# A change to a kernel

A Trainium2 kernel in raw Bass. Each change is traced through the code before it is run; then its result is given, and at the end why.

## The inputs

From the reference program:

~~~python
D_MODEL = 1024
BATCH = 1
SEQ = 256
DEPTH = 2
D_FF = 2816
RWKV_HEADS = 8
RWKV_HEAD_DIM = 64
RWKV_WIDTH = RWKV_HEADS * RWKV_HEAD_DIM
RWKV_DECAY_RANK = 32
RWKV_A_RANK = 32
RWKV_GATE_RANK = 96
MLSTM_HEADS = 4
MLSTM_HEAD_DIM = 128
MLSTM_WIDTH = MLSTM_HEADS * MLSTM_HEAD_DIM
MLSTM_CONV = 4
MLSTM_CHUNK = 128
RWKV_COLS = 3 * RWKV_WIDTH + RWKV_DECAY_RANK + RWKV_A_RANK + RWKV_GATE_RANK
MLSTM_COLS = 4 * MLSTM_WIDTH + 2 * MLSTM_HEADS
GATE_COLS = 2 * D_MODEL
N_IN = RWKV_COLS + MLSTM_COLS + GATE_COLS
RMS_EPS = 1e-6
RWKV_GN_EPS = 64e-5
MLSTM_NORM_EPS = 1e-5
L2_EPS = 1e-12
kernel_name = 'hybrid_rwkv7_mlstm_macaron_adaln'
~~~

The reference program's inputs, by name, type and shape:

~~~text
x: float32 [1, 256, 1024]
c: float32 [1, 1024]
ada_w: float32 [2, 1024, 9216]
ada_b: float32 [2, 9216]
norm_g: float32 [2, 3, 1024]
ffn_w_in: float32 [2, 2, 1024, 5632]
ffn_w_out: float32 [2, 2, 2816, 1024]
mix_w_in: float32 [2, 1024, 5800]
rwkv_mu: float32 [2, 1696]
rwkv_w0: float32 [2, 512]
rwkv_w_up: float32 [2, 32, 512]
rwkv_a0: float32 [2, 512]
rwkv_a_up: float32 [2, 32, 512]
rwkv_g_up: float32 [2, 96, 512]
rwkv_k_k: float32 [2, 512]
rwkv_k_a: float32 [2, 512]
rwkv_r_k: float32 [2, 8, 64]
rwkv_ln_g: float32 [2, 512]
rwkv_ln_b: float32 [2, 512]
mlstm_conv_w: float32 [2, 4, 1024]
mlstm_conv_b: float32 [2, 1024]
mlstm_gate_b: float32 [2, 8]
mlstm_ln_g: float32 [2, 512]
branch_w_rwkv: float32 [2, 512, 1024]
branch_w_mlstm: float32 [2, 512, 1024]
mix_w_out: float32 [2, 1024, 1024]
final_g: float32 [1024]
~~~

## The kernel

This version passes the check below. Parts that the changes do not touch are left out, as marked.

~~~python
from contextlib import ExitStack
import numpy as np
import concourse.bass as bass
from concourse import mybir
F32 = mybir.dt.float32
ALU = mybir.AluOpType
ACT = mybir.ActivationFunctionType
AXX = mybir.AxisListType.X
P = 128
D = 1024
KT = D // P
T = 256
TT = T // P
DEPTH = 2
FF = 2816
NC = FF // P
SLOTS = 4
SLOT = 3 * D
ROUNDS = NC // SLOTS
TAIL = NC - ROUNDS * SLOTS
RW = 512
NH = 4
C_WA = 3 * RW
C_G = C_WA + 64
C_Q = C_G + 96
C_K = C_Q + 512
C_V = C_K + 512
C_O = C_V + 512
C_IF = C_O + 512
C_GR = C_IF + 8
C_GM = C_GR + D
PROJ = [
# ... lines 33 to 40 left out
N_PROJ = len(PROJ)
N_MERGE = KT
N_OUT = 4
N_MIX = N_PROJ + N_MERGE + N_OUT
USES = NC + N_MIX + NC
FILL = [3] * NC + [len(b) for b in PROJ] + [4] * N_MERGE + [1] * N_OUT + [3] * NC
SLOT_OF = [u % SLOTS for u in range(NC + N_MIX)] + [c % SLOTS for c in range(NC)]
assert (NC + N_MIX) % SLOTS == 0
ADA_PRE = 8
ADA_WINDOW = 12
ADA_LAYER = 3 * ADA_WINDOW
DECAY = float(np.exp(-0.5))
RMS_EPS = 1e-6
GN_EPS = 64e-5
ML_EPS = 1e-5
L2_EPS = 1e-12
NEG = -1e30
R_ADA, R_NORM, ROWS_A = 0, 72, 96
RB_MU, RB_MUWA, RB_MUG, RB_W0, RB_A0, RB_KK, RB_KA, RB_RK, RB_LNG, RB_LNB = 0, 12, 13, 14, 18, 22, 26, 30, 34, 38
RB_CW, RB_CB, RB_MLG, RB_BI, RB_BF, ROWS_B = 42, 74, 82, 86, 87, 88
N_PARAM_DMAS = 20
class Steps:
    def __init__(self, name, numbers, sem):
        self.name, self.sem = name, sem
        self.known = numbers.get(name)
        self.numbers = numbers
        self.parts = [{"": 0}]
    def step(self, label=None):
        part = self.parts[-1]
        part[""] += 1
        if label is not None:
            assert label not in part, label
            part[label] = part[""]
        return self.sem, 1
    def next_part(self):
        self.parts.append({"": 0})
    def close(self):
        self.numbers[self.name] = self.parts
    def _value(self, l, n):
        if self.known is None:
            return self.sem, 1
        pre = self.known[0][""]
        if l is None:
            return self.sem, n
        if isinstance(l, str):
            return self.sem, pre + DEPTH * self.known[1][""] + n
        return self.sem, l * self.known[1][""] + (pre + n)
    def at(self, l, label):
        if self.known is None:
            return self.sem, 1
        return self._value(l, self.known[0 if l is None else 2 if isinstance(l, str) else 1][label])
    def last(self, l):
        return self._value(l, self.parts[-1][""])
def trunk(nc, numbers, x_in, c_in, ada_w, ada_b, norm_g, ffn_w_in, ffn_w_out, mix_w_in, rwkv_mu, rwkv_w0,
          rwkv_w_up, rwkv_a0, rwkv_a_up, rwkv_g_up, rwkv_k_k, rwkv_k_a, rwkv_r_k, rwkv_ln_g, rwkv_ln_b,
          conv_w, conv_b, gate_b, mlstm_ln_g, branch_r, branch_m, w_out, final_g, out):
    with ExitStack() as ctx:
        def sb(name, shape):
            return ctx.enter_context(nc.sbuf_tensor(name, shape, F32))
        def sem(name):
            return ctx.enter_context(nc.semaphore(name))
        def view(flat, *shape):
            names = "abcd"[:len(shape)]
            return flat.rearrange("p (" + " ".join(names) + ") -> p " + " ".join(names),
                                  **dict(zip(names, shape)))
        x = sb("x", [P, TT, D])
        xn = sb("xn", [P, TT, D])
        hT = sb("hT", [P, KT, T])
        ring = sb("ring", [P, SLOTS, SLOT])
        ada_stage = sb("ada_stage", [P, 2, KT, 256])
        ada_sum = sb("ada_sum", [P, 3 * D])
        gate_row = sb("gate_row", [P, D])
        shift_c = sb("shift_c", [P, KT])
        scale_c = sb("scale_c", [P, KT])
        cond = sb("cond", [P, KT])
        ss = sb("ss", [P, TT])
        rstd = sb("rstd", [P, TT])
# ... lines 118 to 131 left out
        reset = sb("reset", [P, T])
        eps = sb("eps", [P, 4])
        raw = sb("raw", [P, 12, T + 1])
        raw_wa = sb("raw_wa", [64, T + 1])
# ... lines 136 to 147 left out
        def carve(*shape):
            size = int(np.prod(shape))
            flat = arena[:, taken[0]:taken[0] + size]
            taken[0] += size
            assert taken[0] <= 16128, taken[0]
            return view(flat, *shape)
# ... lines 154 to 189 left out
        shift_tmp = view(xn[:, 0, 0:512], 2, T)
        y_tmp = view(arena[:, 1024:1536], 2, T)
        head_sq = arena[:, 12288:13312]
        branch_gates = view(arena[:, 0:1024], 2, 2, T)
        merged = view(xn[:, :, :].rearrange("p a b -> p (a b)"), KT, T)
        yn_r = xn[:, :, 0:512]
        yn_m = xn[:, :, 512:1024]
        ps = ctx.enter_context(nc.psum_tensor("ps", [P, 8, 512], F32))
        def quad(b):
            return view(ps[:, b, :], 4, P)
        def duo(b):
            return view(ps[:, b, :], 2, T)
        slot_full = [sem(f"slot_full{s}") for s in range(SLOTS)]
        slot_free = sem("slot_free")
        ada_full = [sem(f"ada_full{s}") for s in range(2)]
        ada_done = sem("ada_done")
        small_full = sem("small_full")
        params_full = sem("params_full")
        stored = sem("stored")
        gu_ready = sem("gu_ready")
        sil_ready = sem("sil_ready")
        hid_ready = sem("hid_ready")
        PE = Steps("pe_done", numbers, sem("pe_done"))
        DV = Steps("dve_done", numbers, sem("dve_done"))
        AC = Steps("act_done", numbers, sem("act_done"))
        PO = Steps("pool_done", numbers, sem("pool_done"))
        def landed(l, use):
            s = SLOT_OF[use]
            mine = [16 * FILL[u] * (SLOT_OF[u] == s) for u in range(USES)]
            return slot_full[s], l * sum(mine) + sum(mine[:use + 1])
        def landed_chunk(l, half, j, i):
            base = half * (NC + N_MIX)
            s, value = landed(l, base + i)
            return s, value + j * (16 * FILL[base])
# ... lines 224 to 229 left out
        def freed(l, use):
            return slot_free, l * USES + (use - back[use] + 1 + SLOTS)
        def y_done(l, name):
            if name == "mixer":
                return PE.at(l, "mixer Y")
            use = NC - 1 if name == "half 0" else USES - 1
            return slot_free, l * USES + (use + 1 + SLOTS)
        block = ctx.enter_context(nc.Block())
        @block.sync
        def _(sp):
            def chunk(l, half, col, slot, need):
                sp.wait_ge(slot_free, need)
                win = ffn_w_in[bass.ds(l, 1), half, :, :].rearrange("a (k p) (g n) -> p (a k) g n", p=P, g=2)
                for g in range(2):
                    sp.dma_start(view(ring[:, slot, 0:2048], 8, 2, P)[:, :, g, :], win[:, :, g, bass.ds(col, P)])\
                      .then_inc(slot_full[slot], 16)
                sp.dma_start(view(ring[:, slot, 2048:3072], 1, D),
                             ffn_w_out[bass.ds(l, 1), half, bass.ds(col, P), :].rearrange("a p n -> p a n"))\
                  .then_inc(slot_full[slot], 16)
            def ffn(l, half):
                base = half * (NC + N_MIX)
                for i in range(SLOTS):
                    chunk(l, half, i * P, i, freed(l, base + i)[1])
                with sp.Fori(1, ROUNDS) as j:
                    for i in range(SLOTS):
                        chunk(l, half, j * (SLOTS * P) + i * P, i,
                              l * USES + j * SLOTS + (base + i - SLOTS + 1 + SLOTS))
                for c in range(ROUNDS * SLOTS, NC):
                    chunk(l, half, c * P, c % SLOTS, freed(l, base + c)[1])
            sp.dma_start(rows_a[0:8, :], c_in.rearrange("a (k p) -> (a k) p", p=P)).then_inc(small_full, 16)
            sp.dma_start(x[:, :, :], x_in.rearrange("b (t p) d -> p (b t) d", p=P)).then_inc(small_full, 16)
            with sp.Fori(0, DEPTH) as l:
                ll = bass.ds(l, 1)
                ffn(l, 0)
                win = mix_w_in[ll, :, :].rearrange("a (k p) n -> p (a k) n", p=P)
                for b, pieces in enumerate(PROJ):
                    use = NC + b
                    slot, wide = SLOT_OF[use], sum(w for _, w in pieces)
                    sp.wait_ge(*freed(l, use))
                    dst = view(ring[:, slot, 0:8 * wide], 8, wide)
                    at = 0
                    for col, width in pieces:
                        sp.dma_start(dst[:, :, at:at + width], win[:, :, col:col + width])\
                          .then_inc(slot_full[slot], 16)
                        at += width
                for ct in range(KT):
                    use = NC + N_PROJ + ct
                    slot, cols = SLOT_OF[use], slice(ct * P, ct * P + P)
                    sp.wait_ge(*freed(l, use))
                    for n, (src, rows_) in enumerate((
                            (win[:, :, C_GR + ct * P:C_GR + ct * P + P], 8),
# ... lines 281 to 283 left out
                        at = (0, 1024, 2048, 2560)[n]
                        sp.dma_start(view(ring[:, slot, at:at + rows_ * P], rows_, P), src)\
                          .then_inc(slot_full[slot], 16)
                for n in range(N_OUT):
                    use = NC + N_PROJ + N_MERGE + n
                    slot = SLOT_OF[use]
                    sp.wait_ge(*freed(l, use))
                    sp.dma_start(view(ring[:, slot, 0:2048], 2, D),
                                 w_out[ll, n * 256:n * 256 + 256, :].rearrange("a (k p) n -> p (a k) n", p=P))\
                      .then_inc(slot_full[slot], 16)
                ffn(l, 1)
            sp.wait_ge(*DV.at(DEPTH - 1, "x updated by half 1"))
            sp.dma_start(gate_row[:, :], final_g.rearrange("(a n) -> a n", a=1).broadcast_to([P, D]))\
              .then_inc(small_full, 16)
            for t in range(TT):
                sp.wait_ge(*DV.at("end", f"out {t}"))
                sp.dma_start(out[0, t * P:t * P + P, :], xn[:, t, :]).then_inc(stored, 16)
            sp.wait_ge(stored, TT * 16)
        @block.gpsimd
        def _(po):
            def fill(tile, value, label=None):
                if PO.last(None)[1]:
                    po.wait_ge(*PO.last(None))
                po.memset(tile, value).then_inc(*PO.step(label))
            def keep(tile, op, base, pattern, cm, other, label=None):
                po.wait_ge(*PO.last(None))
                po.affine_select(out=tile, in_=tile, compare_op=op, fill=other, base=base,
                                 pattern=pattern, channel_multiplier=cm).then_inc(*PO.step(label))
            def unit(layer, col, s):
                po.dma_start(ada_stage[:, s, :, :],
                             ada_w[layer, :, bass.ds(col, 256)].rearrange("a (k p) n -> p (a k) n", p=P))\
                  .then_inc(ada_full[s], 16)
            unit(slice(0, 1), 0, 0)
            unit(slice(0, 1), 256, 1)
            fill(rows_b[:, :], 0.0)
            po.memset(cols_m[:, :], 0.0).then_inc(slot_free, SLOTS)
            fill(ident[:, :], 0.0)
            keep(ident[:, :], ALU.not_equal, 0, [[-1, P]], 1, 1.0, "ident")
            fill(ones[:, :], 1.0)
            for n, value in enumerate((RMS_EPS, GN_EPS, ML_EPS)):
                fill(eps[:, n:n + 1], value, "eps" if n == 2 else None)
            for u in range(2, ADA_PRE):
                po.wait_ge(ada_done, 8 * (u - 1))
                unit(slice(0, 1), 256 * u, u % 2)
            fill(raw[:, :, 0:1], 0.0)
            fill(up_wa[0:32, 1, :], 0.0)
            fill(up_wa[32:64, 0, :], 0.0)
            fill(raw_wa[:, 0:1], 0.0)
            fill(raw_g[:, 0:1], 0.0)
            fill(reset[:, :], 1.0)
            keep(view(reset[:, :], 4, 64), ALU.is_gt, 0, [[0, 4], [1, 64]], 0, 0.0)
            fill(headsum[:, :], 1.0)
            keep(headsum[:, 64:128], ALU.is_ge, -64, [[0, 64]], 1, 0.0)
            keep(headsum[:, 0:64], ALU.is_ge, 63, [[0, 64]], -1, 0.0)
            fill(ident2[:, :], 0.0)
            keep(ident2[:, :], ALU.not_equal, 0, [[-1, 64]], 1, 1.0)
            keep(ident2[:, :], ALU.not_equal, -64, [[-1, 64]], 1, 1.0)
            fill(neg_mask[:, :], 0.0)
            keep(neg_mask[:, :], ALU.is_ge, 0, [[1, P]], -1, NEG)
            def diagonal_blocks(tile, size):
                v = view(tile, P // size, size)
                keep(v, ALU.is_ge, 0, [[-size, P // size], [0, size]], 1, 0.0)
                keep(v, ALU.is_ge, size - 1, [[size, P // size], [0, size]], -1, 0.0)
# ... lines 347 to 354 left out
            for n in (2, 1):
                po.wait_ge(*PO.last(None))
                po.tensor_tensor(mask_n[:, n, :], mask_n[:, n, :], mask_n[:, n - 1, :], ALU.subtract)\
                  .then_inc(*PO.step("constants" if n == 1 else None))
            PO.next_part()
            with po.Fori(0, DEPTH) as l:
                sibling = po.snap(l * -1 + 1)
                for first, pairs, layer, col in ((0, 14, l, 2 * D), (28, 4, sibling, 0)):
                    with po.Fori(0, pairs) as j:
                        for s in range(2):
                            po.wait_ge(ada_done, l * (8 * ADA_LAYER) + j * 16 + 8 * (ADA_PRE + first + s - 1))
                            unit(bass.ds(layer, 1), j * 512 + (col + 256 * s), s)
            PO.close()
        @block.scalar
        def _(ac):
            def act(out_, in_, func, label=None, **kw):
                nc.scalar.activation(out_, in_, func, **kw).then_inc(*AC.step(label))
            def root_mean(l, name):
                for t in range(TT):
                    act(xn[:, t, :], x[:, t, :], ACT.Square, accum_out=ss[:, t:t + 1])
                ac.wait_ge(*AC.last(l))
                act(ss[:, :], ss[:, :], ACT.Sqrt, name + " root", scale=1.0 / D, bias=eps[:, 0:1])
            def modulated(l, name):
                ac.wait_ge(*DV.at(l, name + " columns"))
                for k in (0, 1, 4, 5):
                    ac.wait_ge(*PE.at(l, name + f" turned {k // 2}"))
                    act(hT[:, k, :], duo(4 + k // 2)[:, k % 2, :], ACT.Identity,
                        name + f" hT {k // 2}" if k % 2 else None,
                        scale=scale_c[:, k:k + 1], bias=shift_c[:, k:k + 1])
            def ffn(l, half):
                def silu(n, i):
                    ac.wait_ge(gu_ready, n + 1)
                    ac.wait_ge(hid_ready, n + 1)
                    nc.scalar.activation(sil[:, i % 2, :], ps[:, 4 + i % 2, 0:256], ACT.Silu).then_inc(sil_ready, 1)
                with ac.Fori(0, ROUNDS) as j:
                    for i in range(SLOTS):
                        silu(l * (2 * NC) + j * SLOTS + (half * NC + i), i)
                for i in range(ROUNDS * SLOTS, NC):
                    silu(l * (2 * NC) + (half * NC + i), i)
            ac.wait_ge(*PE.at(None, "c columns"))
            act(cond[:, :], ps[:, 4, 0:8], ACT.Silu, "cond")
            AC.next_part()
            ac.wait_ge(*PO.at(None, "constants"))
            ac.wait_ge(small_full, 32)
            with ac.Fori(0, DEPTH) as l:
                def rows(src):
                    return src.rearrange("a (r p) -> (a r) p", p=P)
                ll = bass.ds(l, 1)
                params = (
                    (rows_a[R_ADA:R_ADA + 72, :], rows(ada_b[ll, :])),
                    (rows_a[R_NORM:R_NORM + 24, :], norm_g[ll, :, :].rearrange("a n (r p) -> (a n r) p", p=P)),
                    (rows_b[RB_MU:RB_MU + 12, :], rows(rwkv_mu[ll, 0:C_WA])),
                    (rows_b[RB_MUWA:RB_MUWA + 1, 0:64], rwkv_mu[ll, C_WA:C_G]),
                    (rows_b[RB_MUG:RB_MUG + 1, 0:96], rwkv_mu[ll, C_G:C_Q]),
                    (rows_b[RB_W0:RB_W0 + 4, :], rows(rwkv_w0[ll, :])),
                    (rows_b[RB_A0:RB_A0 + 4, :], rows(rwkv_a0[ll, :])),
                    (rows_b[RB_KK:RB_KK + 4, :], rows(rwkv_k_k[ll, :])),
                    (rows_b[RB_KA:RB_KA + 4, :], rows(rwkv_k_a[ll, :])),
# ... lines 413 to 418 left out
                    (rows_b[RB_BI:RB_BI + 1, 0:4], gate_b[ll, 0:4]),
                    (rows_b[RB_BF:RB_BF + 1, 0:4], gate_b[ll, 4:8]),
                    (up_wa[0:32, 0, :], rwkv_w_up[ll, :, :].rearrange("a r n -> (a r) n")),
                    (up_wa[32:64, 1, :], rwkv_a_up[ll, :, :].rearrange("a r n -> (a r) n")),
                    (up_g[:, :], rwkv_g_up[ll, :, :].rearrange("a r n -> (a r) n")),
                )
                assert len(params) == N_PARAM_DMAS
                for dst, src in params:
                    ac.dma_start(dst, src).then_inc(params_full, 16)
                ac.wait_ge(*PE.at(l, "params"))
                act(par_a[:, 0:ROWS_A], ps[:, 4, 0:ROWS_A], ACT.Copy)
                act(par_b[:, 0:ROWS_B], ps[:, 4, 128:128 + ROWS_B], ACT.Copy, "params")
                root_mean(l, "norm 0")
                modulated(l, "norm 0")
                ffn(l, 0)
                ac.wait_ge(*DV.at(l, "x updated by half 0"))
                root_mean(l, "norm 1")
                modulated(l, "norm 1")
                for b in range(6):
                    ac.wait_ge(*PE.at(l, f"proj {b}"))
                    act(raw[:, 2 * b:2 * b + 2, 1:T + 1], duo(b), ACT.Copy, f"proj {b}")
                ac.wait_ge(*PE.at(l, "low rank"))
                act(raw_wa[:, 1:T + 1], ps[0:64, 6, 0:256], ACT.Copy)
                act(raw_g[:, 1:T + 1], ps[0:96, 6, 256:512], ACT.Copy, "low rank")
                li, fp, fa, lf, b_, c_, m_, nm, en, wg, im = range(11)
                R = rows_m[0:4]
                ac.wait_ge(*PE.at(l, "i f"))
                act(R[:, li, :], ps[0:4, 7, 0:256], ACT.Identity, bias=par_b[0:4, RB_BI:RB_BI + 1])
                act(R[:, fp, :], ps[0:4, 7, 256:512], ACT.Identity, "i f", bias=par_b[0:4, RB_BF:RB_BF + 1])
                ac.wait_ge(*AC.last(l))
                act(R[:, fa, :], R[:, fp, :], ACT.Abs)
# ... lines 450 to 472 left out
                for h in range(NH):
                    act(wk[:, h, :], quad(5)[:, h, :], ACT.Copy, "wk" if h == 3 else None,
                        scale=cols_m[:, 16 + h:17 + h])
                for b, bank in ((0, 5), (1, 4)):
                    ac.wait_ge(*PE.at(l, f"state {b}"))
                    act(c_aug[:, 2 * b:2 * b + 2, :], duo(bank)[:, :, 0:129], ACT.Copy, f"state {b}")
                ac.wait_ge(*DV.at(l, "m variance"))
                act(stat[:, 1, 0:8], stat[:, 1, 0:8], ACT.Sqrt, "m deviation", scale=1.0 / P, bias=eps[:, 2:3])
                for g in range(2):
                    for q in range(2):
                        p = 2 * g + q
                        ac.wait_ge(*(DV.at(l, f"prep {p - 1}") if q else
                                     DV.at(l, "y 0" if g else "y_m")))
                        ac.wait_ge(*PE.at(l, f"up {p}"))
                        act(sw, ps[:, 4, 0:256], ACT.Sigmoid, bias=par_b[:, RB_W0 + p:RB_W0 + p + 1])
# ... lines 488 to 508 left out
                    act(az[:, :, 64:128], view(ps[:, 6, :], 8, 64), ACT.Copy, f"z0 {g}")
                    def copy(label, dst, bank):
                        for n in range(2):
                            ac.wait_ge(*PE.at(l, f"{label} {g} {n}"))
                            act(dst(n), quad(3 * n + bank), ACT.Copy, f"{label} {g} {n}")
                    copy("p2t", lambda n: p2t[:, 4 * n:4 * n + 4, :], 1)
                    copy("p4t", lambda n: m_t[:, 4 * n:4 * n + 4, 0, :], 1)
# ... lines 516 to 523 left out
                ac.wait_ge(*DV.at(l, "r variance"))
                act(stat[:, 1, :], stat[:, 1, :], ACT.Sqrt, "r deviation", scale=1.0 / 64, bias=eps[:, 1:2])
                for ct in range(KT):
                    ac.wait_ge(*PE.at(l, f"gates {ct}"))
# ... lines 528 to 532 left out
                modulated(l, "norm 2")
                ffn(l, 1)
                ac.wait_ge(*DV.at(l, "x updated by half 1"))
                act(tiny[:, 3:4], tiny[:, 1:2], ACT.Copy)
            AC.next_part()
            root_mean("end", "final")
            AC.close()
        @block.vector
        def _(dv):
            V = nc.vector
            def link(l, ins, label=None):
                ins.then_inc(*DV.step(label))
                dv.wait_ge(*DV.last(l))
            def free(ins, label=None):
                ins.then_inc(*DV.step(label))
            def ada(before, u, ks, stage_full, col):
                s = u % 2
                if ks[0] == 0:
                    dv.wait_ge(ada_full[s], stage_full)
                dst = ada_sum[:, bass.ds(col, 256)]
                for k in ks:
                    if k == 0:
                        V.tensor_scalar(dst, ada_stage[:, s, 0, :], cond[:, 0:1], None, ALU.mult)\
                         .then_inc(ada_done, 1)
                    else:
                        dv.wait_ge(ada_done, before + k)
                        V.scalar_tensor_tensor(dst, ada_stage[:, s, k, :], cond[:, k:k + 1], dst,
                                               ALU.mult, ALU.add).then_inc(ada_done, 1)
            def ada_unit(l, window, u, ks=range(8)):
                n = ADA_PRE + window * ADA_WINDOW + u
                ada(l * (8 * ADA_LAYER) + 8 * n, n, ks, l * (8 * ADA_LAYER) + 16 * (n // 2 + 1), 256 * u)
            def norm(l, name, gain_rows, shift_rows, scale_rows):
                dv.wait_ge(*AC.at(l, name + " root"))
                link(l, V.reciprocal(rstd[:, :], ss[:, :]))
                for t in range(TT):
                    free(V.tensor_scalar(xn[:, t, :], x[:, t, :], rstd[:, t:t + 1], None, ALU.mult),
                         name + f" xn {t}")
                dv.wait_ge(*PE.at(l, name + " columns"))
                free(V.tensor_tensor(shift_c[:, :], ps[:, 3, 0:8], par_a[:, shift_rows:shift_rows + 8], ALU.add))
                link(l, V.tensor_tensor(scale_c[:, :], ps[:, 3, 8:16], par_a[:, scale_rows:scale_rows + 8], ALU.add))
                link(l, V.scalar_tensor_tensor(scale_c[:, :], scale_c[:, :], 1.0,
                                               par_a[:, gain_rows:gain_rows + 8], ALU.add, ALU.mult),
                     name + " columns")
                for k in (2, 3, 6, 7):
                    dv.wait_ge(*PE.at(l, name + f" turned {k // 2}"))
                    free(V.tensor_scalar(hT[:, k, :], duo(4 + k // 2)[:, k % 2, :], scale_c[:, k:k + 1],
                                         shift_c[:, k:k + 1], ALU.mult, ALU.add),
                         name + f" hT {k // 2}" if k % 2 else None)
            def residual(l, name, factor):
                for n in range(2):
                    dv.wait_ge(*PE.at(l, name + f" gate {n}"))
                    free(V.tensor_scalar(gate_row[:, n * 512:n * 512 + 512], ps[:, 6 + n, :], factor, factor,
                                         ALU.mult, ALU.add))
                dv.wait_ge(*y_done(l, name))
                dv.wait_ge(*DV.last(l))
                for t in range(TT):
                    for n in range(2):
                        cols = slice(n * 512, n * 512 + 512)
                        free(V.tensor_tensor(xn[:, t, cols], ps[:, 2 * t + n, :], gate_row[:, cols], ALU.mult),
                             name + " Y read" if t == n == 1 else None)
                dv.wait_ge(*DV.last(l))
                for t in range(TT):
                    free(V.tensor_tensor(x[:, t, :], x[:, t, :], xn[:, t, :], ALU.add),
                         "x updated by " + name if t else None)
                dv.wait_ge(*DV.last(l))
            def ffn(l, half):
                window = 2 * half
                base = half * (NC + N_MIX)
                def chunk(n, i, use):
                    dv.wait_ge(sil_ready, n + 1)
                    dv.wait_ge(slot_free, use - 2 + 1 + SLOTS)
                    V.tensor_tensor(hid[:, i % 2, :], sil[:, i % 2, :], ps[:, 4 + i % 2, 256:512], ALU.mult)\
                     .then_inc(hid_ready, 1)
                with dv.Fori(0, ROUNDS) as j:
                    for i in range(SLOTS):
                        chunk(l * (2 * NC) + j * SLOTS + (half * NC + i), i, l * USES + j * SLOTS + (base + i))
                        u = i // 2
                        n = ADA_PRE + window * ADA_WINDOW + u
                        ada(l * (8 * ADA_LAYER) + j * 16 + 8 * n, u, range(4 * (i % 2), 4 * (i % 2) + 4),
                            l * (8 * ADA_LAYER) + j * 16 + 16 * (n // 2 + 1), j * 512 + 256 * u)
                for i in range(ROUNDS * SLOTS, NC):
                    chunk(l * (2 * NC) + (half * NC + i), i, l * USES + (base + i))
                for u in range(2 * ROUNDS, ADA_WINDOW):
                    ada_unit(l, window, u)
            def head_norm(l, y4, groups, size, name):
                mean, var = stat[:, 0, 0:groups], stat[:, 1, 0:groups]
                def per_head(a):
                    return view(a, 2, groups // 2).unsqueeze(3).broadcast_to([P, 2, groups // 2, size])
                for t in range(2):
                    free(V.tensor_reduce(view(mean, 2, groups // 2)[:, t, :], y4[:, t], AXX, ALU.add))
                dv.wait_ge(*DV.last(l))
                link(l, V.tensor_scalar(mean, mean, 1.0 / size, None, ALU.mult))
                link(l, V.tensor_tensor(y4, y4, per_head(mean), ALU.subtract))
                sqv = head_sq[:, :].rearrange("p (a b c) -> p a b c", a=2, b=groups // 2)
                link(l, V.tensor_tensor(sqv, y4, y4, ALU.mult))
                for t in range(2):
                    free(V.tensor_reduce(view(var, 2, groups // 2)[:, t, :], sqv[:, t], AXX, ALU.add),
                         name + " variance" if t else None)
                dv.wait_ge(*AC.at(l, name + " deviation"))
                link(l, V.reciprocal(var, var))
                link(l, V.tensor_tensor(y4, y4, per_head(var), ALU.mult), name + " normed")
            dv.wait_ge(*AC.at(None, "cond"))
            for u in range(ADA_PRE):
                ada(8 * u, u, range(8), 16 * (u // 2 + 1), D + 256 * u)
            V.memset(stat[:, :, :], 0.0).then_inc(hid_ready, 2)
            DV.next_part()
            dv.wait_ge(hid_ready, 2)
            dv.wait_ge(*PO.at(None, "constants"))
            dv.wait_ge(small_full, 32)
            with dv.Fori(0, DEPTH) as l:
                dv.wait_ge(*AC.at(l, "params"))
                link(l, V.tensor_scalar(one_m_ka[:, :], par_b[:, RB_KA:RB_KA + 4], -1.0, 1.0, ALU.mult, ALU.add))
                norm(l, "norm 0", R_NORM, R_ADA, R_ADA + 8)
                ffn(l, 0)
                residual(l, "half 0", 0.5)
                norm(l, "norm 1", R_NORM + 8, R_ADA + 24, R_ADA + 32)
                dv.wait_ge(*PE.at(l, "norm 1 columns"))
                for u in range(0, 6):
                    ada_unit(l, 1, u)
                free(V.memset(v_aug[:, :, :, 128:129], 1.0))
                link(l, V.memset(conv_in[:, :, 0:3], 0.0))
                def shift(cur, prev, mu, dst, label, scratch):
                    link(l, V.tensor_tensor(scratch, prev, cur, ALU.subtract))
                    link(l, V.scalar_tensor_tensor(dst, scratch, mu, cur, ALU.mult, ALU.add), label)
                for i in range(12):
                    if i % 2 == 0:
                        dv.wait_ge(*AC.at(l, f"proj {i // 2}"))
                    shift(raw[:, i, 1:T + 1], raw[:, i, 0:T], par_b[:, RB_MU + i:RB_MU + i + 1],
                          raw[:, i, 1:T + 1], f"shifted {i}", shift_tmp[:, i % 2, :])
                dv.wait_ge(*AC.at(l, "low rank"))
                shift(raw_wa[:, 1:T + 1], raw_wa[:, 0:T], par_b[0:64, RB_MUWA:RB_MUWA + 1], low_wa[:, :], None,
                      shift_tmp[0:64, 0, :])
# ... lines 665 to 667 left out
                R = rows_m[0:4]
# ... lines 669 to 682 left out
                for i in range(8):
                    if i % 2 == 0:
                        dv.wait_ge(*AC.at(l, f"qk {i // 2}"))
                    def tap(w):
                        return par_b[:, RB_CW + 8 * w + i:RB_CW + 8 * w + i + 1]
                    link(l, V.tensor_scalar(qk[:, i, :], conv_in[:, i, 3:T + 3], tap(3),
                                            par_b[:, RB_CB + i:RB_CB + i + 1], ALU.mult, ALU.add))
                    for w in range(3):
                        link(l, V.scalar_tensor_tensor(qk[:, i, :], conv_in[:, i, w:w + T], tap(w), qk[:, i, :],
                                                       ALU.mult, ALU.add),
                             "convolved" if i == 7 and w == 2 else None)
                for t in range(TT):
                    dv.wait_ge(*PE.at(l, f"v {t}"))
# ... lines 696 to 699 left out
                for c in range(2):
                    for h in range(NH):
                        free(V.scalar_tensor_tensor(
                            e_t[:, 4 * c + h, :], duo(2 + h // 2)[:, h % 2, c * P:c * P + P],
                            cols_m[:, 4 * c + h:4 * c + h + 1], neg_mask[:, :], ALU.add, ALU.min),
                            "e args" if c == 1 and h == 3 else None)
                dv.wait_ge(*AC.at(l, "e"))
                scale = float(P) ** -0.5
# ... lines 708 to 722 left out
                for c in range(2):
                    free(V.tensor_tensor(ym4[:, c], num[:, 4 * c:4 * c + 4, 0:128],
                                         stat[:, 2, 4 * c:4 * c + 4].unsqueeze(2).broadcast_to([P, 4, P]),
                                         ALU.mult), "num read" if c else None)
                dv.wait_ge(*DV.last(l))
                head_norm(l, ym4, 8, P, "m")
                for h in range(NH):
                    dv.wait_ge(*PE.at(l, f"y_m {h // 2}"))
                    free(V.scalar_tensor_tensor(y_m[:, h, :], duo(h // 2)[:, h % 2, :],
                                                par_b[:, RB_MLG + h:RB_MLG + h + 1], sig_o[:, h, :],
                                                ALU.mult, ALU.mult), "y_m" if h == 3 else None)
                for g in range(2):
                    for q in range(2):
# ... lines 736 to 767 left out
                    for n in range(2):
                        dv.wait_ge(*PE.at(l, f"m_n {g} {n}"))
                        four = slice(4 * n, 4 * n + 4)
                        for m in range(3):
                            free(V.tensor_tensor(m_n[:, m, n::2, :], quad(4 + n),
                                                 mask_n[:, m:m + 1, :].broadcast_to([P, 4, P]), ALU.mult),
                                 f"m_n {g} {n}" if m == 2 else None)
                        free(V.tensor_tensor(xt[:, four, :], m_t[:, four, 0, :],
                                             ident[:, :].unsqueeze(1).broadcast_to([P, 4, P]), ALU.add),
                             f"xt 1 {g} {n}")
                    def evac(label, n, dst, bank):
                        dv.wait_ge(*PE.at(l, f"{label} {g} {n}"))
                        free(V.tensor_copy(dst, quad(3 * n + bank)), f"{label} {g} {n}")
                    def grow(label, n):
                        dv.wait_ge(*PE.at(l, f"{label} {g} {n}"))
                        four = xt[:, 4 * n:4 * n + 4, :]
                        free(V.tensor_tensor(four, four, quad(3 * n + 2), ALU.add), f"{label} {g} {n}")
# ... lines 785 to 797 left out
                    def by_chunk(a):
                        return a.rearrange("p (q c) n -> p c q n", q=2)
# ... lines 800 to 820 left out
                for p in range(4):
# ... lines 822 to 827 left out
                    free(V.tensor_tensor(y_r[:, p, :], scratch, duo(2 + p // 2)[:, p % 2, :], ALU.mult),
                         "y_r" if p == 3 else None)
                for ct in range(KT):
                    sg = branch_gates[:, ct % 2]
# ... lines 832 to 850 left out
        def _(pe):
            def mm(out_, lhsT, rhs, start=True, stop=True, **kw):
                return nc.tensor.matmul(out_, lhsT, rhs, start=start, stop=stop, **kw)
            def turn(out_, in_):
                n = in_.shape[0]
                return nc.tensor.transpose(out_, in_, ident[0:n, 0:n])
            def columns(l, name):
                for n in range(16):
                    last = mm(ps[:, 3, n:n + 1], ada_sum[:, D + n * P:D + n * P + P], ones[:, 0:1])
                last.then_inc(*PE.step(name + " columns"))
            def gate(l, name, rows_, owed=None):
                for n in range(2):
                    first = mm(ps[:, 6 + n, :], ones[:, 0:P], ada_sum[:, n * 512:n * 512 + 512])
                    if n == 0 and owed is not None:
                        first.then_inc(slot_free, 1)
                    for r in range(4):
                        row = R_ADA + rows_ + 4 * n + r
                        last = mm(ps[:, 6 + n, r * P:r * P + P], ident[0:ROWS_A, row:row + 1].broadcast_to([ROWS_A, P]),
                                  rows_a[0:ROWS_A, :], start=False, skip_group_check=True)
                    last.then_inc(*PE.step(name + f" gate {n}"))
            def turned(l, name):
                for k2 in range(4):
                    for k in (2 * k2, 2 * k2 + 1):
                        for t in range(TT):
                            pe.wait_ge(*DV.at(l, name + f" xn {t}"))
                            last = turn(duo(4 + k2)[:, k % 2, t * P:t * P + P], xn[:, t, k * P:k * P + P])
                    last.then_inc(*PE.step(name + f" turned {k2}"))
            def ffn(l, half, name):
                use0 = half * (NC + N_MIX)
                def up(n, i, full):
                    w = view(ring[:, i % SLOTS, 0:2048], 8, 2, P)
                    pe.wait_ge(*full)
                    pe.wait_ge(hid_ready, n + 1)
                    for g in range(2):
                        for k in range(KT):
                            last = mm(duo(4 + i % 2)[:, g, :], w[:, k, g, :], hT[:, k, :], start=(k == 0),
                                      stop=(k == KT - 1))
                    last.then_inc(gu_ready, 1)
                def down(n, i, first, over):
                    pe.wait_ge(hid_ready, n + 3)
                    for t in range(TT):
                        for m in range(2):
                            last = mm(ps[:, 2 * t + m, :], hid[:, i % 2, t * P:t * P + P],
                                      ring[:, i % SLOTS, 2048 + m * 512:2560 + m * 512], start=first, stop=over)
                    last.then_inc(slot_free, 1)
                n0 = half * NC
                up(l * (2 * NC) + n0, 0, landed(l, use0))
                up(l * (2 * NC) + (n0 + 1), 1, landed(l, use0 + 1))
                down(l * (2 * NC) + n0, 0, True, False)
                with pe.Fori(0, ROUNDS - 1) as j:
                    for i in range(1, SLOTS + 1):
                        s, value = landed(l, use0 + i + 1)
                        up(l * (2 * NC) + j * SLOTS + (n0 + i + 1), i + 1, (s, value + j * (16 * FILL[use0])))
                        down(l * (2 * NC) + j * SLOTS + (n0 + i), i, False, False)
                for c in range((ROUNDS - 1) * SLOTS + 1, NC):
                    if c + 1 < NC:
                        up(l * (2 * NC) + (n0 + c + 1), c + 1, landed(l, use0 + c + 1))
                    down(l * (2 * NC) + (n0 + c), c, False, c == NC - 1)
            def norm(l, name):
                columns(l, name)
                turned(l, name)
                for n in (0, 2):
                    pe.wait_ge(*AC.at(l, name + f" hT {n}"))
                for n in (1, 3):
                    pe.wait_ge(*DV.at(l, name + f" hT {n}"))
            def window_summed(l, window):
                pe.wait_ge(ada_done, l * (8 * ADA_LAYER) + 8 * (ADA_PRE + (window + 1) * ADA_WINDOW))
            pe.wait_ge(small_full, 32)
            pe.wait_ge(*PO.at(None, "ident"))
            turn(ps[:, 4, 0:8], rows_a[0:8, :]).then_inc(*PE.step("c columns"))
            pe.wait_ge(*PO.at(None, "constants"))
            PE.next_part()
            with pe.Fori(0, DEPTH) as l:
                pe.wait_ge(params_full, l * (16 * N_PARAM_DMAS) + 16 * N_PARAM_DMAS)
                turn(ps[:, 4, 0:ROWS_A], rows_a[0:ROWS_A, :])
                turn(ps[:, 4, 128:128 + ROWS_B], rows_b[0:ROWS_B, :]).then_inc(*PE.step("params"))
                pe.wait_ge(ada_done, l * (8 * ADA_LAYER) + 8 * ADA_PRE)
                pe.wait_ge(*AC.at(l, "params"))
                norm(l, "norm 0")
                ffn(l, 0, "half 0")
                window_summed(l, 0)
                gate(l, "half 0", R_ADA + 16)
                pe.wait_ge(*DV.at(l, "half 0 Y read"))
                norm(l, "norm 1")
                owed = [False]
                def block_of(b):
                    use = NC + b
                    pe.wait_ge(*landed(l, use))
                    wide = sum(w for _, w in PROJ[b])
                    return view(ring[:, SLOT_OF[use], 0:8 * wide], 8, wide)
                def product(out_, w, cols, tokens=None):
                    for k in range(KT):
                        if tokens is None:
                            last = mm(out_, w[:, k, cols], hT[:, k, :], start=(k == 0), stop=(k == KT - 1))
                        else:
                            last = mm(out_, hT[:, k, tokens], w[:, k, cols], start=(k == 0), stop=(k == KT - 1))
                        if k == 0 and owed[0]:
                            last.then_inc(slot_free, 1)
                            owed[0] = False
                    return last
# ... lines 951 to 999 left out
                R = rows_m[0:4]
                def head_rows(h):
                    return ident[0:4, h:h + 1].broadcast_to([4, P])
# ... lines 1003 to 1035 left out
                for i in range(8):
                    c, h = divmod(i, NH)
                    dst = ps[:, i // 2, (i % 2) * 256:(i % 2) * 256 + 129]
                    last = mm(dst, e_t[:, i, :], v_aug[:, c, h, :], stop=(c == 0))
                    if c:
                        last = mm(dst, q_in[:, h, :], c_aug[:, h, :], start=False)
                last.then_inc(*PE.step("num"))
                def r_up(p):
                    mm(ps[:, 4, 0:256], up_wa[:, 0, p * P:p * P + P], low_wa[:, :])
                    mm(ps[:, 4, 256:512], up_wa[:, 1, p * P:p * P + P], low_wa[:, :])\
                        .then_inc(*PE.step(f"up {p}"))
# ... lines 1047 to 1055 left out
                for g in range(2):
                    for q in range(2):
                        p = 2 * g + q
                        if p:
                            pe.wait_ge(*(AC.at(l, f"sigmoids {p - 1}") if q else DV.at(l, "y 0")))
                            r_up(p)
                        pe.wait_ge(*AC.at(l, f"kk squared {p}"))
# ... lines 1063 to 1096 left out
                    def batch(label, n, bank, lhsT, rhs, waits):
                        for w in waits:
                            pe.wait_ge(*w)
                        for i in range(4 * n, 4 * n + 4):
                            if rhs is None:
                                last = turn(quad(3 * n + bank)[:, i % 4, :], lhsT(i))
                            else:
                                last = mm(quad(3 * n + bank)[:, i % 4, :], lhsT(i), rhs(i))
                        last.then_inc(*PE.step(f"{label} {g} {n}"))
                    def of(tile):
                        return lambda i: tile[:, i, :]
# ... lines 1108 to 1139 left out
                    def chunks(i, t, first, end):
                        for c in range(max(2 * t, first), min(2 * t + 2, end)):
                            yield c, slice(64 * (c % 2), 64 * (c % 2) + 64)
# ... lines 1143 to 1154 left out
                    def state(q, c):
                        return h_s[:, 3 * q, :] if c == 1 else s_s[:, 2 * q + c - 2, :]
                    def y_of(i):
                        q, t, h = i // 4, i // 2 % 2, i % 2
                        return ps[:, 7 * h, (2 * t + q) * 64:(2 * t + q) * 64 + 64]
                    def y_local(some):
                        for i, q, t, hh in some:
                            mm(y_of(i), mrb(i), uz[:, i, 64:128], start=i < 2, skip_group_check=True)
                            mm(y_of(i), mrk(i), v_tm[:, q, t, hh], start=False, skip_group_check=True)
# ... lines 1164 to 1240 left out
_INS = ["x", "c", "ada_w", "ada_b", "norm_g", "ffn_w_in", "ffn_w_out", "mix_w_in", "rwkv_mu", "rwkv_w0",
# ... lines 1242 to 1244 left out
def kernel(**inputs):
# ... lines 1246 to 1249 left out
    for _ in range(2):
        nc = _bacc.Bacc("TRN2", target_bir_lowering=False, num_devices=1)
        args = [nc.dram_tensor(name, a.shape, mybir.dt.from_np(a.dtype), kind="ExternalInput").ap()
                for name, a in arrays.items()]
        args.append(nc.dram_tensor("out_dram", (1, T, D), F32, kind="ExternalOutput").ap())
# ... lines 1255 to 1258 left out
~~~

## The check

Each version is built for the chip and then run in the instruction-level simulator with its race detector on. The run must end, and the outputs must be finite and agree with the reference within bounds. A version can fail by a data race, a semaphore race, a deadlock, NaN or inf, wrong values, a read of memory that it has not written, or a refusal by the build. The simulator fills memory that was never written with NaN and refuses most reads of bytes that still belong to an earlier tile.

## Change 1, to the kernel above

~~~diff
--- before.py
+++ after.py
@@ -202,6 +202,7 @@
         slot_full = [sem(f"slot_full{s}") for s in range(SLOTS)]
         slot_free = sem("slot_free")
         ada_full = [sem(f"ada_full{s}") for s in range(2)]
+        ring_ada = [sem(f"ring_ada{s}") for s in range(SLOTS)]
         ada_done = sem("ada_done")
         small_full = sem("small_full")
         params_full = sem("params_full")
@@ -258,6 +259,11 @@
                     chunk(l, half, c * P, c % SLOTS, freed(l, base + c)[1])
             sp.dma_start(rows_a[0:8, :], c_in.rearrange("a (k p) -> (a k) p", p=P)).then_inc(small_full, 16)
             sp.dma_start(x[:, :, :], x_in.rearrange("b (t p) d -> p (b t) d", p=P)).then_inc(small_full, 16)
+            for n in range(SLOTS):
+                sp.dma_start(view(ring[:, n, 0:2048], 8, 256),
+                             ada_w[0, :, 256 * (2 + n):256 * (3 + n)].rearrange("(k p) n -> p k n", p=P))\
+                  .then_inc(ring_ada[n], 16)
+            sp.wait_ge(ada_done, 8 * (2 + SLOTS))
             with sp.Fori(0, DEPTH) as l:
                 ll = bass.ds(l, 1)
                 ffn(l, 0)
@@ -322,8 +328,8 @@
             fill(ones[:, :], 1.0)
             for n, value in enumerate((RMS_EPS, GN_EPS, ML_EPS)):
                 fill(eps[:, n:n + 1], value, "eps" if n == 2 else None)
-            for u in range(2, ADA_PRE):
-                po.wait_ge(ada_done, 8 * (u - 1))
+            for u in range(2 + SLOTS, ADA_PRE):
+                po.wait_ge(ada_done, 8 * (u - 1 - SLOTS))
                 unit(slice(0, 1), 256 * u, u % 2)
             fill(raw[:, :, 0:1], 0.0)
             fill(up_wa[0:32, 1, :], 0.0)
@@ -394,7 +400,7 @@
             ac.wait_ge(*PE.at(None, "c columns"))
             act(cond[:, :], ps[:, 4, 0:8], ACT.Silu, "cond")
             AC.next_part()
-            ac.wait_ge(*PO.at(None, "constants"))
+            ac.wait_ge(*PO.at(None, "eps"))
             ac.wait_ge(small_full, 32)
             with ac.Fori(0, DEPTH) as l:
                 def rows(src):
@@ -431,6 +437,7 @@
                 root_mean(l, "norm 0")
                 modulated(l, "norm 0")
                 ffn(l, 0)
+                ac.wait_ge(*PO.at(None, "constants"))
                 ac.wait_ge(*DV.at(l, "x updated by half 0"))
                 root_mean(l, "norm 1")
                 modulated(l, "norm 1")
@@ -545,22 +552,24 @@
                 dv.wait_ge(*DV.last(l))
             def free(ins, label=None):
                 ins.then_inc(*DV.step(label))
-            def ada(before, u, ks, stage_full, col):
+            def ada(before, u, ks, stage_full, col, stage=None):
                 s = u % 2
-                if ks[0] == 0:
-                    dv.wait_ge(ada_full[s], stage_full)
+                if stage is None:
+                    stage = ada_stage[:, s]
+                    if ks[0] == 0:
+                        dv.wait_ge(ada_full[s], stage_full)
                 dst = ada_sum[:, bass.ds(col, 256)]
                 for k in ks:
                     if k == 0:
-                        V.tensor_scalar(dst, ada_stage[:, s, 0, :], cond[:, 0:1], None, ALU.mult)\
+                        V.tensor_scalar(dst, stage[:, 0, :], cond[:, 0:1], None, ALU.mult)\
                          .then_inc(ada_done, 1)
                     else:
                         dv.wait_ge(ada_done, before + k)
-                        V.scalar_tensor_tensor(dst, ada_stage[:, s, k, :], cond[:, k:k + 1], dst,
+                        V.scalar_tensor_tensor(dst, stage[:, k, :], cond[:, k:k + 1], dst,
                                                ALU.mult, ALU.add).then_inc(ada_done, 1)
             def ada_unit(l, window, u, ks=range(8)):
                 n = ADA_PRE + window * ADA_WINDOW + u
-                ada(l * (8 * ADA_LAYER) + 8 * n, n, ks, l * (8 * ADA_LAYER) + 16 * (n // 2 + 1), 256 * u)
+                ada(l * (8 * ADA_LAYER) + 8 * n, n, ks, l * (8 * ADA_LAYER) + 16 * ((n - SLOTS) // 2 + 1), 256 * u)
             def norm(l, name, gain_rows, shift_rows, scale_rows):
                 dv.wait_ge(*AC.at(l, name + " root"))
                 link(l, V.reciprocal(rstd[:, :], ss[:, :]))
@@ -609,7 +618,7 @@
                         u = i // 2
                         n = ADA_PRE + window * ADA_WINDOW + u
                         ada(l * (8 * ADA_LAYER) + j * 16 + 8 * n, u, range(4 * (i % 2), 4 * (i % 2) + 4),
-                            l * (8 * ADA_LAYER) + j * 16 + 16 * (n // 2 + 1), j * 512 + 256 * u)
+                            l * (8 * ADA_LAYER) + j * 16 + 16 * ((n - SLOTS) // 2 + 1), j * 512 + 256 * u)
                 for i in range(ROUNDS * SLOTS, NC):
                     chunk(l * (2 * NC) + (half * NC + i), i, l * USES + (base + i))
                 for u in range(2 * ROUNDS, ADA_WINDOW):
@@ -633,11 +642,14 @@
                 link(l, V.tensor_tensor(y4, y4, per_head(var), ALU.mult), name + " normed")
             dv.wait_ge(*AC.at(None, "cond"))
             for u in range(ADA_PRE):
-                ada(8 * u, u, range(8), 16 * (u // 2 + 1), D + 256 * u)
+                if 2 <= u < 2 + SLOTS:
+                    dv.wait_ge(ring_ada[u - 2], 16)
+                    ada(8 * u, u, range(8), None, D + 256 * u, view(ring[:, u - 2, 0:2048], 8, 256))
+                else:
+                    ada(8 * u, u, range(8), 16 if u < 2 else 32, D + 256 * u)
             V.memset(stat[:, :, :], 0.0).then_inc(hid_ready, 2)
             DV.next_part()
             dv.wait_ge(hid_ready, 2)
-            dv.wait_ge(*PO.at(None, "constants"))
             dv.wait_ge(small_full, 32)
             with dv.Fori(0, DEPTH) as l:
                 dv.wait_ge(*AC.at(l, "params"))
@@ -646,6 +658,7 @@
                 ffn(l, 0)
                 residual(l, "half 0", 0.5)
                 norm(l, "norm 1", R_NORM + 8, R_ADA + 24, R_ADA + 32)
+                dv.wait_ge(*PO.at(None, "constants"))
                 dv.wait_ge(*PE.at(l, "norm 1 columns"))
                 for u in range(0, 6):
                     ada_unit(l, 1, u)
@@ -918,7 +931,8 @@
             pe.wait_ge(small_full, 32)
             pe.wait_ge(*PO.at(None, "ident"))
             turn(ps[:, 4, 0:8], rows_a[0:8, :]).then_inc(*PE.step("c columns"))
-            pe.wait_ge(*PO.at(None, "constants"))
+            pe.wait_ge(*PO.at(None, "eps"))
+            pe.wait_ge(*AC.at(None, "cond"))
             PE.next_part()
             with pe.Fori(0, DEPTH) as l:
                 pe.wait_ge(params_full, l * (16 * N_PARAM_DMAS) + 16 * N_PARAM_DMAS)
@@ -932,6 +946,7 @@
                 gate(l, "half 0", R_ADA + 16)
                 pe.wait_ge(*DV.at(l, "half 0 Y read"))
                 norm(l, "norm 1")
+                pe.wait_ge(*PO.at(None, "constants"))
                 owed = [False]
                 def block_of(b):
                     use = NC + b
~~~

### Trace

1. The hunks in order.
   - Four semaphores `ring_ada0..3` are added.
   - SP gains four DMAs of `ada_w` into `ring[:, n, 0:2048]`, then a wait for `ada_done` at 48.
   - Pool issues only units 6 and 7 in its prelude.
   - ACT waits for `eps` in place of `constants`, and takes `constants` after `ffn(l, 0)`.
   - `ada` takes an optional `stage`. Two stage counts use `(n - SLOTS) // 2`.
   - The DVE prelude reads ring slots 0 to 3 for units 2 to 5. Its `constants` wait moves after norm 1.
   - PE waits for `eps` and `cond`, and takes `constants` after norm 1.

2. New operands. `view(ring[:, n, 0:2048], 8, 256)` has shape [128, 8, 256]. The source `ada_w[0, :, 256 * (2 + n):256 * (3 + n)]`, rearranged, is [128, 8, 256] too. For n=0 the columns are 512..767, and for n=3 they are 1280..1535. The old `unit(slice(0, 1), 256 * u, ...)` for u=2 and u=5 took the same columns. DVE sends unit u to `D + 256 * u`. The slot holds 3072 floats, so 2048 fit. The DVE operand is fp32 SBUF of width 256. `ada_stage[:, s]` leaves out trailing indices and yields [P, KT, 256], in the style of `R = rows_m[0:4]` followed by `R[:, li, :]`. No new SBUF tile is made.

3. Does DVE read the ring before the data lands? Each DMA adds 16 to its own `ring_ada[n]`. DVE waits 16 on `ring_ada[u - 2]` before unit u. The Trainium skill's DMA page says the full 16 means all data landed, and warns about DMAs sharing a semaphore. Here each has its own, so the value is unambiguous.

4. Can a chunk DMA overwrite the ring while DVE reads it? Only SP writes the ring afterwards, and it first waits `ada_done` at 8 * 6 = 48. Units 0 to 5 add 8 each on DVE in order, and step k=1..7 waits `before + k`. For unit 5, `before` is 40 and the eighth increment gives 48, attached to its last read of ring slot 3. Unit 6 cannot supply it, since it follows on the same strict FIFO queue. PE reads the ring only after `slot_full`, which those later chunks increment. `slot_full` and `slot_free` counts are untouched.

5. Prelude staging. Units 0 and 1 fill stages 0 and 1, bringing each `ada_full` to 16. Pool at u=6 waits 8 * (6-1-4) = 8, so unit 0 has been read, and refills stage 0. At u=7 it waits 16, so unit 1 has been read, and refills stage 1. DVE waits 16 for u<2 and 32 for u=6 and 7. The second DMA on a stage is issued only after DVE has passed the first wait, so no two DMAs mix on one count.

6. Loop staging. The first loop unit is n=8 on stage 0, its third fill: 16 * ((8-4)//2+1) = 48. Pool issues it after `ada_done` reaches 8 * (8+0+0-1) = 56, which is the end of unit 6, the last reader of stage 0. A middle unit, n=20: the new count is 16 * 9 = 144. Stage 0 has by then two prelude fills and loop units 8, 10, ..., 20, seven of them, nine in all. The last of layer 0, n=43: 16 * 20 = 320, and stage 1 holds 2 + 18 = 20 fills. Layer 1, n=8: 288 + 48 = 336, fill 21. Inside `ffn`, the j term adds 16 per trip and two units pass per trip, one per stage. Both formulas agree.

7. Could the stage waits form a cycle? Pool reaches `ident` and `eps` before it waits on `ada_done`. PE turns c after `ident`, ACT makes `cond`, DVE starts unit 0, and Pool continues at 8. SP's wait at 48 needs units 0 to 5, whose DMAs are all issued ahead of that wait. The loop units need Pool past `constants`, and nothing Pool does before that needs SP chunks. No cycle is left.

8. What does ACT touch before the later `constants` wait? The first item is the parameter DMAs. `rows_b` is filled first on Pool, and every later `fill` waits for `PO.last`, so `eps` implies it is complete. `up_wa` is suspicious: Pool fills `[0:32, 1, :]` and `[32:64, 0, :]` possibly at the same time as DMAs into `[0:32, 0, :]` and `[32:64, 1, :]`. The four rectangles are disjoint. `up_g` has no Pool fill in the printed lines. `N_PARAM_DMAS` is 20; 14 entries are printed and six are left out, matching the six row groups RK, LNG, LNB, CW, CB and MLG, all in `rows_b`. `rows_a` is overwritten only after `c columns`, because ACT waited for PE and for `small_full` at 32. `root_mean` uses `eps[:, 0:1]`, which is filled before the label. `raw` and `raw_wa` come after the new wait.

9. What does PE touch earlier? `ident` and `ones` both precede `eps`. `columns`, `turned`, `gate` and `ffn` use only these, `ada_sum`, `xn`, `rows_a`, `hT`, the ring and `hid`. `headsum`, `ident2` and masks do not appear in them. Bank 4 holds the c columns that ACT reads for `cond`, and the next PE write there is the params turn. PE waits for `AC.at(None, "cond")`, and `params_full` also comes from DMAs queued behind `cond`. No bank conflict results.

10. What does DVE touch earlier? `one_m_ka`, `norm`, `ffn`, `residual` and norm 1 read par tiles, `x`, `ss`, PSUM, `sil` and stages. `neg_mask`, `mask_n` and `ident` appear only after the new wait. `small_full` still covers `x`. The lines allocating some constants and Pool lines 347 to 354 are left out. The printed constant tiles are filled once and used in both layers, so their bytes cannot be working space for layer 0's early phases. The printed `cols_m` uses are past the new waits as well.

11. Semaphore values. `PO.at(None, "eps")` selects part 0, where the label is set at n=2. After `next_part` Pool makes no more steps, so the `constants` wait, repeated in layer 1, is satisfied at once there. Its increments are serialised by Pool's own waits, so `eps` has one meaning.

12. No fault was found. The riskiest access is the DVE read of `ring[:, 3, 0:2048]` against SP's first chunk write, closed by `sp.wait_ge(ada_done, 8 * (2 + SLOTS))`. Next is the shifted `ada_full` count, which closes at 48, 320 and 336. Residual risk lies in lines left out. The forecast is a pass.

Verdict before the run: it passes the check (chance of passing: 91 in 100).

### Result

The version passed the check.

## Why change 1 passed

A near version failed with a data race:

~~~text
PsumBankConflict: PSUM bank conflict (core 0): PE WRITE(ps) and the earlier Activation READ(ps) both use PSUM bank 4, partitions 0-31, and nothing orders them: the earlier instruction is Activation instruction #1 and engine PE is only synchronized with Activation instructions through #0.
Prior Instruction I-987 : ACT Activation wait:S[pe_done]>=1 out=[dt.float32@cond_set:[[8, 128], [1, 8]]] in=[dt.float32@ps_set+2048:[[4096, 128], [1, 8]], 0, 1, 0] func=ActivationFunctionType.Silu  update:S[act_done]++1
[cut]
~~~

From that version to this one:

~~~diff
--- before.py
+++ after.py
@@ -933,4 +933,5 @@
             turn(ps[:, 4, 0:8], rows_a[0:8, :]).then_inc(*PE.step("c columns"))
             pe.wait_ge(*PO.at(None, "eps"))
+            pe.wait_ge(*AC.at(None, "cond"))
             PE.next_part()
             with pe.Fori(0, DEPTH) as l:
~~~

The fragile place is PSUM bank 4. ACT reads it in `act(cond[:, :], ps[:, 4, 0:8], ACT.Silu, "cond")`, and PE next overwrites it with `turn(ps[:, 4, 0:ROWS_A], rows_a[0:ROWS_A, :])`.

The kernel before the change ordered the two through `pe.wait_ge(*PO.at(None, "constants"))`. Before `constants`, Pool waited for `ada_done` up to 8 * (7 - 1) = 48, and DVE produces those counts only after `dv.wait_ge(*AC.at(None, "cond"))`. The change waits for `eps` instead, which Pool reaches before any `ada_done` wait, so that chain is gone. PE's own wait for `ada_done` at 64 stands after the two turns.

`pe.wait_ge(*AC.at(None, "cond"))` restores the order. Without it, the near version's message names I-987, the `Silu` that reads PSUM and writes `cond_set`, as Activation instruction #1, while PE is synchronized only through #0. The message does not print the PE instruction; it is likely the first params turn.

The `params_full` wait does not help: the parameter DMAs are issued from ACT after the activation, but the PSUM page says a sequencer waits only for dispatch of earlier instructions, not completion. The deciding rule, from the message and that page, is that two engines on one bank and quadrant need an order. No run here shows the chip.

The trace in hindsight. Step 9 decided it: it found the ACT read and the PE write in bank 4 and closed them with `pe.wait_ge(*AC.at(None, "cond"))`. One sentence of step 1 is false as written: "Pool issues only units 6 and 7 in its prelude". Pool also still issues units 0 and 1 through its two `unit(slice(0, 1), ...)` calls, as step 5 counts; only the loop over `u` is cut to 6 and 7. The conclusions of the other steps hold. One remark in step 9 is too weak to carry an argument: "`params_full` also comes from DMAs queued behind `cond`" holds in program order, yet the near version kept that wait and still raced. Step 12 ranked the ring read as riskiest and left this bank unnamed.

Recounted: SP's wait is 8 * 6 = 48; the stage counts are 48, 144, 320 and 336, for fills 3, 9, 20 and 21; parameter DMAs are 14 printed plus six left out. Step 8's row groups and step 10's point on constant bytes lean on left-out lines; the pass settles them for the simulator only.

To carry over. When a late cross-engine wait is replaced by an earlier one, list every order the old wait gave through other engines, PSUM bank reuse included. Do not count a DMA queued behind an activation as proof that the activation finished.
